# A change to a kernel

A Trainium2 kernel in Tile. Each change is traced through the code before it is run; then its result is given, and at the end why.

## The inputs

From the reference program:

~~~python
D_MODEL = 1024
BATCH = 1
SEQ = 512
DEPTH = 2
N_META = 16
D_ATTN = 512
D_REC = 512
D_MIX = D_ATTN + D_REC
ATTN_HEADS = 4
ATTN_HEAD_DIM = 64
V_HEAD_DIM = 2 * ATTN_HEAD_DIM
ROPE_DIM = ATTN_HEAD_DIM // 4
ROPE_THETA = 500000.0
REC_BLOCKS = 8
REC_BLOCK_DIM = D_REC // REC_BLOCKS
CONV_WIDTH = 4
LRU_C = 8.0
D_FF = -(-8 * D_MODEL // (3 * 256)) * 256
Q_BLOCK = 128
EPS = 1e-6
N_IN = 3 * D_ATTN + 2 * D_REC
CHUNK = 64
QBLOCK = 128
MIX_WIDTH = D_MODEL
HEAD_DIM = 64
CONV_WIDTH_2 = MIX_WIDTH // 4
CONV_K = 3
ATT_WIDTH = (MIX_WIDTH - CONV_WIDTH_2) // 2
DSA_HEADS = ATT_WIDTH // HEAD_DIM
CHK_HEADS = ATT_WIDTH // HEAD_DIM
ROPE_DIM_2 = HEAD_DIM // 4
IDX_HEADS = 8
IDX_DIM = 32
IDX_ROPE_DIM = IDX_DIM // 4
TOPK_MAX = 256
BAND_CHUNKS = 8
REL_CLIP = 128
REL_SIZE = (CHUNK - 1) + REL_CLIP + 1
MEM_LEN = 256
MEM_HEADS = 4
MEM_HEAD_DIM = D_MODEL // MEM_HEADS
D_FF_2 = 4 * D_MODEL
LN_EPS = 1e-5
ALPHA = (2.0 * DEPTH) ** 0.25
BETA = (8.0 * DEPTH) ** -0.25
def setup_inputs(seed=0):
    out = dict(first_inputs(seed))
    for name, value in second_inputs(seed + 1).items():
        if name != "x":
            out[name + "_2"] = value
    return out
def setup_inputs(seed=0):
    import zlib
    import numpy as np
    out = dict(_drawn_inputs(seed))
    spreads = {}
    factors = {'q_norm_g': 3.429, 'k_norm_g': 3.094, 'lambda_q2': 2.729, 'b_rg': 8.0, 'b_ig': 8.0}
    for name, (base, spread) in spreads.items():
        noise = np.random.default_rng([zlib.crc32(name.encode()), seed]).standard_normal(out[name].shape)
        drawn = base * np.exp(spread * noise) if base else spread * noise
        out[name] = __import__('jax').numpy.asarray(drawn.astype(out[name].dtype))
    for name, factor in factors.items():
        out[name] = (out[name] * factor).astype(out[name].dtype)
    return out
~~~

## The kernel

This version passes the check below. Parts that the changes do not touch are left out, as marked.

~~~python
import itertools
import math
from contextlib import ExitStack
import concourse.bass as bass
import concourse.tile as tile
from concourse import mybir
from concourse._compat import with_exitstack
F32 = mybir.dt.float32
F32R = mybir.dt.float32r
BF = mybir.dt.bfloat16
I32 = mybir.dt.int32
AF = mybir.ActivationFunctionType
OP = mybir.AluOpType
AX = mybir.AxisListType
D = 1024
S = 512
NM = 16
T = S + NM
FF1 = 2816
FF2 = 4096
SWAP = [i + 8 if i < 8 else i - 8 if i < 16 else i for i in range(32)]
G_MIX, G_FFN, QG, KG, SUB, CW, CB, BRG, BIG, LRU, RECG, LAM = 0, 8, 16, 17, 18, 19, 35, 39, 43, 47, 51, 55
N_PAR1 = 59
C_ID, C_BLK, C_MASK = 0, 128, 130
C_COS = C_MASK + 240
C_SIN = C_COS + T
C_INV = C_SIN + T
N_CST = C_INV + 4
LN_G, LN_B, CW2 = 0, 24, 48
N_PAR2 = 54
ALPHA = 4.0 ** 0.25
TWO_PI = (6.28125, float.fromhex("0x1.fb4p-10"), 2 * math.pi - 6.28125 - float.fromhex("0x1.fb4p-10"))
SWAP4 = [i + 4 if i < 4 else i - 4 if i < 8 else i for i in range(32)]
RSQRT = (0.7235756368277992, -0.8286977591370136, 0.7162484347877347, -0.6910104446405826)
LOW = -1e30
TAKEN = -3e38
@with_exitstack
def both_blocks(ctx: ExitStack, tc: tile.TileContext, xT, cst, par1, w1in, w1out, w1gu, w1dn, wgate,
                memT, pos, par2, rel, w2in, w2mix, w2mq, w2mkv, w2mo, w2f1, w2f2, out):
    nc = tc.nc
    consts = ctx.enter_context(tc.tile_pool(name="consts", bufs=1))
    wpool = ctx.enter_context(tc.tile_pool(name="w", bufs=1))
    res = ctx.enter_context(tc.tile_pool(name="res", bufs=1))
    psum = ctx.enter_context(tc.tile_pool(name="psum", bufs=1, space=bass.MemoryType.PSUM))
    BANKS = {"mm": 3, "sc": 2, "tr": 1, "av": 1, "bc": 1}
    EXTRA = {"mix1": None, "ff1": None, "mix2": "tr", "cross": "tr", "ff2": None}
    extra, turns = None, {}
    ALL = [(0, 264), (264, 528)]
    REAL = [(16, 528)]
    h = []
    for k in range(8):
        h.append(res.tile([128, T], F32, name=f"h{k}"))
    cs = consts.tile([128, C_COS], F32)
    ct = consts.tile([128, N_CST - C_COS], F32)
    xa = [(res.tile([128, T], F32R, name=f"xh{k}"), res.tile([128, T], F32R, name=f"xl{k}")) for k in range(8)]
    ident = cs[:, C_ID:C_ID + 128]
    blk = cs[:, C_BLK:C_BLK + 2]
    ones = consts.tile([128, 128], F32)
    nc.vector.memset(ones, 1.0 / D)
    one2 = consts.tile([128, 2], F32)
    nc.vector.memset(one2, 1.0)
    ident_b = consts.tile([128, 128], BF)
    mask_b = consts.tile([128, 240], BF)
    cos1, sin1 = ct[:, :T], ct[:, T:2 * T]
    inv = ct[:, 2 * T:]
    def f(ap):
        return ap.bitcast(F32)
    def weight(src, kt=8):
        raw = wpool.tile([128, 8, 128], F32, name="wraw", bufs=3)
        nc.sync.dma_start(raw[:, :kt], src)
        hi = wpool.tile([128, 8, 128], F32R, name="whi", bufs=3)
        nc.scalar.copy(hi[:, :kt], raw[:, :kt])
        lo = wpool.tile([128, 8, 128], F32R, name="wlo", bufs=3)
        nc.vector.tensor_sub(lo[:, :kt], raw[:, :kt], f(hi[:, :kt]))
        return hi, lo
    def mm3(ps, wh, wl, xh, xl, first, last):
        nc.tensor.matmul(ps, wh, xh, start=first, stop=False)
        nc.tensor.matmul(ps, wh, xl, start=False, stop=False)
        nc.tensor.matmul(ps, wl, xh, start=False, stop=last)
    def bank(name):
        n = turns[name] = turns.get(name, 0) + 1
        if name == extra and n % (BANKS[name] + 1) == 0:
            name = "bc"
        return psum.tile([128, 512], F32, name=name, bufs=BANKS[name])
    def share(part):
        nonlocal extra
        extra = EXTRA[part]
    def proj(w, xs, spans):
        got = []
        for a, b in spans:
            ps = bank("mm")
            for k, (xh, xl) in enumerate(xs):
                mm3(ps[:, :b - a], w[0][:, k], w[1][:, k], xh[:, a:b], xl[:, a:b], k == 0, k == len(xs) - 1)
            got.append((ps[:, :b - a], a, b))
        return got
    def split(hi, lo, x):
        nc.scalar.copy(hi, x)
        nc.vector.tensor_sub(lo, x, f(hi))
    def pieces(p, hi, lo, scale):
        nc.scalar.activation(hi, p, AF.Copy, scale=scale)
        nc.vector.scalar_tensor_tensor(lo, p, scale, f(hi), op0=OP.mult, op1=OP.subtract)
    def rsqrt(pool, v, rows, n):
        y = pool.tile([128, 16], F32, name="nwy", bufs=3)
        t = pool.tile([128, 16], F32, name="nwt", bufs=3)
        v, y, t = v[:rows, :n], y[:rows, :n], t[:rows, :n]
        nc.vector.tensor_scalar(y.bitcast(I32), v.bitcast(I32), -0.5, 1597463007.0, op0=OP.mult, op1=OP.add)
        u = pool.tile([128, 16], F32, name="nwu", bufs=3)[:rows, :n]
# ... lines 108 to 115 left out
    def rnorm(pool, xs, a, b, rhs, n, eps):
        c = rhs.shape[1]
        ch = 88 if (b - a) % 88 == 0 else 128
        J = (b - a) // ch
        ps = bank("av")
        for j in range(J):
            for e, x in enumerate(xs):
                nc.tensor.matmul(ps[:ch, 2 * j:2 * j + 2], x[:, a + ch * j:a + ch * j + ch], rhs[:, :2], start=e == 0,
                                 stop=e == len(xs) - 1)
        v = pool.tile([128, 16], F32, name="nwv", bufs=3)
        nc.vector.tensor_scalar(v[:ch, :2 * J], ps[:ch, :2 * J], 1.0 / n, eps, op0=OP.mult, op1=OP.add)
        y = rsqrt(pool, v, ch, 2 * J)
        got = []
        per = J if J * ch <= 512 else J // 2
        if rhs is blk:
            rep = pool.tile([128, 12, 64], F32, name="nrep", bufs=1)
            nc.scalar.copy(rep[:ch, :2 * J], y[:, :, None].to_broadcast([ch, 2 * J, 64]))
        for j0 in range(0, J, per):
            ps = bank("bc")
            for j in range(j0, j0 + per):
                src = rep[:ch, 2 * j:2 * j + 2].rearrange("p a b -> p (a b)") if rhs is blk else \
                    y[:, 2 * j:2 * j + 1].to_broadcast([ch, 128])
                nc.tensor.transpose(ps[:, ch * (j - j0):ch * (j - j0 + 1)], src, ident[:ch, :ch])
            got.append((ps[:, :ch * per], a + ch * j0, a + ch * (j0 + per)))
        return got
    def sumsq(pool, tiles, a, b):
        acc = pool.tile([128, T], F32, name="ss_acc", bufs=1)
        sq = pool.tile([128, T], F32, name="ss_sq", bufs=1)
        for i, t in enumerate(tiles):
            o = sq if i else acc
            nc.gpsimd.tensor_mul(o[:, a:b], t[:, a:b], t[:, a:b])
            if i:
                nc.gpsimd.tensor_add(acc[:, a:b], acc[:, a:b], sq[:, a:b])
        return [acc]
    WOUT = ((0, 1, 2, 3, 4, 5, 6, 7),)
    PAIRS = 3
    TOPK = (1, 2, 3)
    STEPS2 = ('I', 'V', 'i1', 'i2', 'i3', 'Q1', 'Q0', 'K', 'Q2', 'C0', 'd0', 'A00', 'C1', 'A01', 'p', 'A10', 'A11', 'C2', 'v0', 'd2', 'v1', 'p', 'p', 'd3', 'A20', 'd1', 'A21')
    STEPS1 = ("q01", "a0", "q2", "a1", "g01", "q3", "a2", "g2", "a3", "g3")
    QROWS = [(0, 16)] + [(16 + 128 * i, 144 + 128 * i) for i in range(4)]
    KEYS = [128, 256, 384, 512, 528]
    for l in range(2):
        share("mix1")
        lam_init = 0.8 - 0.6 * math.exp(-0.3 * l)
        late = REAL if l == 1 else ALL
        l0 = late[0][0]
        with ExitStack() as lay:
            small = lay.enter_context(tc.tile_pool(name="small", bufs=1))
            par = small.tile([128, N_PAR1], F32)
            nc.sync.dma_start(par, par1[l])
            def col(c):
                return par[:, c:c + 1]
            def prep(gain, a, b):
                for k in range(8):
                    hi, lo = xa[k]
                    nc.scalar.activation(hi[:, a:b], h[k][:, a:b], AF.Copy, scale=col(gain + k))
                    nc.vector.scalar_tensor_tensor(lo[:, a:b], h[k][:, a:b], col(gain + k), f(hi[:, a:b]),
                                                   op0=OP.mult, op1=OP.subtract)
            w0 = None
            if l == 0:
                w0 = weight(w1in[l, 12])
                for k in range(8):
                    nc.sync.dma_start(h[k], xT[k])
                nc.sync.dma_start(cs, cst[:, :C_COS])
                nc.vector.tensor_copy(ident_b, ident)
                nc.vector.tensor_copy(mask_b, cs[:, C_MASK:])
            prep(G_MIX, 0, T)
            if l == 0:
                with tc.tile_pool(name="first", bufs=1) as fp:
                    acc = fp.tile([128, T], F32)
                    for k in range(8):
                        sq = fp.tile([128, T], F32, name="sq", bufs=3)
                        nc.scalar.activation(sq if k else acc, h[k], AF.Square)
                        if k:
                            nc.vector.tensor_add(acc, acc, sq)
                    rows = rnorm(small, [acc], 0, T, one2, D, 1e-6)
            else:
                rows = rnorm(small, sumsq(small, h, 0, T), 0, T, one2, D, 1e-6)
            rbc = small.tile([128, T], F32, name="rbc", bufs=1)
            for p, a, b in rows:
                nc.scalar.copy(rbc[:, a:b], p)
            lt = small.tile([128, 8], F32)
            nc.vector.tensor_mul(lt[:, 0:1], col(LAM), col(LAM + 1))
# ... lines 199 to 205 left out
            gs = small.tile([128, 10], F32)
# ... lines 207 to 209 left out
            lc = small.tile([128, 9, 4], F32)
            L = par[:, LRU:LRU + 4]
# ... lines 212 to 226 left out
            with ExitStack() as mixer:
                actb = mixer.enter_context(tc.tile_pool(name="actb", bufs=1))
                at = mixer.enter_context(tc.tile_pool(name="at", bufs=1))
                with ExitStack() as recs:
                    rec = recs.enter_context(tc.tile_pool(name="rec", bufs=1, side="right"))
                    wg = wpool.tile([128, 8, 128], F32, name="wraw", bufs=3)
                    nc.sync.dma_start(wg, wgate[l])
                    wgh = rec.tile([128, 8, 128], F32R)
                    wgl = rec.tile([128, 8, 128], F32R)
# ... lines 236 to 239 left out
                    for i in range(4):
                        w = weight(w1in[l, 12 + i]) if i or w0 is None else w0
                        xr = rec.tile([128, T + 3], F32, name="xr", bufs=1)
# ... lines 243 to 245 left out
                        xc = rec.tile([128, T], F32, name="xc", bufs=1)
# ... lines 247 to 250 left out
                        xch = rec.tile([128, T], F32R, name="xch", bufs=1)
                        xcl = rec.tile([128, T], F32R, name="xcl", bufs=1)
                        split(xch, xcl, xc)
                        rg = rec.tile([128, T], F32, name="rg", bufs=1)
                        ig = rec.tile([128, T], F32, name="ig", bufs=1)
# ... lines 256 to 263 left out
                        d = rec.tile([128, T], F32, name="d", bufs=1)
# ... lines 265 to 273 left out
                        hh = at.tile([128, T], F32, name=f"hh{i}", bufs=1)
# ... lines 275 to 277 left out
                odd = odds.enter_context(tc.tile_pool(name="odd", bufs=1, side="right"))
                heads, mix = {}, [None] * 8
                def qkv(hd):
                    pool = at if hd % 2 == 0 else odd
                    qs = pool.tile([128, 2, T], F32R, name="qs", bufs=1)
                    k1 = pool.tile([128, 2, T], F32R, name="k1", bufs=1)
                    k2 = pool.tile([128, 2, T], F32R, name="k2", bufs=1)
                    for m, gain, spans in ((4 + hd, col(KG), ALL), (hd, gs[:, 0:1], late)):
                        w = weight(w1in[l, m])
                        raw = at.tile([128, T], F32, name="raw", bufs=3)
                        sq = at.tile([128, T], F32, name="sq", bufs=1)
# ... lines 289 to 298 left out
                        hi = at.tile([128, T], F32R, name="nh", bufs=1)
                        lo = at.tile([128, T], F32R, name="nl", bufs=1)
# ... lines 301 to 310 left out
                    raw = at.tile([128, T], F32, name="raw", bufs=3)
                    for p, a, b in proj(w, xa, ALL):
                        nc.vector.tensor_mul(raw[:, a:b], p, rbc[:, a:b])
                    vh = pool.tile([128, 5, 128], F32R, name="vh", bufs=1)
                    vl = pool.tile([128, 5, 128], F32R, name="vl", bufs=1)
# ... lines 316 to 326 left out
                def attend1(hd):
                    qs, k1, k2, vh, vl = heads[hd]
                    oT = at.tile([128, T], F32, name="oT", bufs=1)
                    sq = at.tile([128, T], F32, name="osq", bufs=1)
                    for grp in range(2):
# ... lines 332 to 334 left out
                        ath = at.tile([128, 5, 272], F32R, name="ath", bufs=1)
                        atl = at.tile([128, 5, 272], F32R, name="atl", bufs=1)
# ... lines 337 to 339 left out
                        for i in tiles:
# ... lines 341 to 345 left out
                            st = at.tile([128, 12], F32, name="st", bufs=3)
                            for c in range(2):
                                p = at.tile([128, T], F32, name="p", bufs=3)
# ... lines 349 to 396 left out
                    hi = actb.tile([128, T], F32R, name=f"bh{hd}")
                    lo = actb.tile([128, T], F32R, name=f"bl{hd}")
                    split(hi[:, l0:], lo[:, l0:], oT[:, l0:])
                    mix[hd] = hi, lo
                def gate(hd):
                    w = weight(w1in[l, 16 + hd])
                    gt = at.tile([128, T], F32, name="raw", bufs=3)
                    for p, a, b in proj(w, xa, late):
                        nc.vector.tensor_mul(gt[:, a:b], p, rbc[:, a:b])
                    nc.scalar.activation(gt[:, l0:], gt[:, l0:], AF.Gelu_apprx_tanh)
                    nc.vector.tensor_mul(hs[hd][:, l0:], hs[hd][:, l0:], gt[:, l0:])
                def recout():
                    rows = rnorm(small, sumsq(small, hs, l0, T), l0, T, one2, 512, 1e-6)
                    t2 = [at.tile([128, 2, T], F32R, name=n, bufs=1) for n in ("qs", "k1", "k2")]
                    t1 = [at.tile([128, 5, 128], F32R, name=n, bufs=1).rearrange("p a b -> p (a b)") for n in ("vh", "vl")]
                    spare = [t[:, e] for t in t2 for e in range(2)] + t1
                    for i in range(4):
                        for p, a, b in rows:
                            nc.vector.scalar_tensor_tensor(hs[i][:, a:b], hs[i][:, a:b], col(RECG + i), p, op0=OP.mult, op1=OP.mult)
                        hi, lo = spare[2 * i], spare[2 * i + 1]
                        split(hi[:, l0:T], lo[:, l0:T], hs[i][:, l0:])
                        mix[4 + i] = hi, lo
                def w_out(ks):
                    for m in range(8):
                        w = weight(w1out[l, m])
                        for a, b in late:
                            ps = bank("mm")
                            for k in ks:
                                mm3(ps[:, :b - a], w[0][:, k], w[1][:, k], mix[k][0][:, a:b], mix[k][1][:, a:b], k == ks[0],
                                    k == ks[-1])
                            nc.vector.tensor_add(h[m][:, a:b], h[m][:, a:b], ps[:, :b - a])
# ... lines 428 to 434 left out
            with ExitStack() as ffn:
                share("ff1")
                ff = ffn.enter_context(tc.tile_pool(name="ff", bufs=1))
                prep(G_FFN, l0, T)
                r2 = small.tile([128, T], F32, name="rbc", bufs=1)
                for p, a, b in rnorm(small, sumsq(small, h, l0, T), l0, T, one2, D, 1e-6):
                    nc.scalar.copy(r2[:, a:b], p)
                f0 = 0
                for nf in (8, 7, 7):
                    ys = []
                    for i in range(nf):
                        wg_ = weight(w1gu[l, 2 * (f0 + i)])
                        sg = ff.tile([128, T], F32, name="sg", bufs=3)
                        for p, a, b in proj(wg_, xa, late):
                            nc.vector.tensor_mul(sg[:, a:b], p, r2[:, a:b])
                        nc.scalar.activation(sg[:, l0:], sg[:, l0:], AF.Silu)
                        wu_ = weight(w1gu[l, 2 * (f0 + i) + 1])
                        su = ff.tile([128, T], F32, name="su", bufs=3)
                        for p, a, b in proj(wu_, xa, late):
                            nc.vector.tensor_mul(su[:, a:b], p, r2[:, a:b])
                        nc.vector.tensor_mul(su[:, l0:], su[:, l0:], sg[:, l0:])
                        hi = ff.tile([128, T], F32R, name=f"yh{i}")
                        lo = ff.tile([128, T], F32R, name=f"yl{i}")
                        split(hi[:, l0:], lo[:, l0:], su[:, l0:])
                        ys.append((hi, lo))
                    for m in range(8):
                        w = weight(w1dn[l, m, :, f0:f0 + nf], nf)
                        for p, a, b in proj(w, ys, late):
                            nc.vector.tensor_add(h[m][:, a:b], h[m][:, a:b], p)
                    f0 += nf
    FULL = [(0, S)]
    HALF = [(0, 256), (256, 512)]
    QT = [(128 * i, 128 * i + 128) for i in range(4)]
    x2 = [(hi[:, :S], lo[:, :S]) for hi, lo in xa]
    def X(k, a, b):
        return h[k][:, NM + a:NM + b]
    def phase(nm, w, xs, evac, head=0, tail=0, after=None):
        def one(ms, spans):
            ws = {}
            for sp in spans:
                for m in ms:
                    if m not in ws:
                        ws[m] = weight(w(m))
                    for p, a, b in proj(ws[m], xs, [sp]):
                        evac(m, p, a, b)
                if after and ms and ms[-1] == nm - 1:
                    after(*sp)
        one(list(range(head)), HALF)
        for m in range(head, nm - tail):
            one([m], FULL)
        one(list(range(nm - tail, nm)), HALF)
    with ExitStack() as blk2:
        sm = blk2.enter_context(tc.tile_pool(name="sm", bufs=1))
        tabs = []
        with tc.tile_pool(name="tab", bufs=1) as tb:
            halfpi = tb.tile([128, 1], F32)
            nc.vector.memset(halfpi, math.pi / 2)
            pi = tb.tile([128, S], I32)
            nc.sync.dma_start(pi, bass.AP(tensor=pos.tensor, offset=pos.offset, ap=[[0, 128], [1, S]]))
            pf = tb.tile([128, S], F32)
            nc.vector.tensor_copy(pf, pi)
            for n in range(2):
                ang = tb.tile([128, S], F32, name="ang")
                tn = tb.tile([128, S], F32, name="tn")
                if n:
                    co = sm.tile([128, S], F32, name="co")
                    si = sm.tile([128, S], F32, name="si")
                else:
                    co, si = cos1[:, :S], sin1[:, :S]
                nc.vector.tensor_scalar(ang, pf, inv[:, 2 * n:2 * n + 1], None, op0=OP.mult)
# ... lines 505 to 512 left out
                nc.scalar.activation(co, ang, AF.Sin, bias=halfpi, scale=-1.0)
                tabs.append((co, si))
        def parts(pool, name, shape=None, **kw):
            return (pool.tile(shape or [128, S], F32R, name=name + "h", **kw),
                    pool.tile(shape or [128, S], F32R, name=name + "l", **kw))
        def rope(p, a, b, tab, swap):
            co, si = tab
            t = sm.tile([128, S], F32, name="rt", bufs=1)
            u = sm.tile([128, S], F32, name="ru", bufs=1)
            nc.vector.stream_shuffle(t[:, a:b], p, swap)
            nc.vector.tensor_mul(u[:, a:b], p, co[:, a:b])
            nc.gpsimd.tensor_mul(t[:, a:b], t[:, a:b], si[:, a:b])
            nc.vector.tensor_add(u[:, a:b], u[:, a:b], t[:, a:b])
            return u[:, a:b]
        class Norm:
            def __init__(self, pool, g, b, xs, store=False):
                self.pool, self.g, self.b, self.xs, self.store = pool, g, b, xs, store
                self.acc = pool.tile([128, S], F32, name="acc")
            def add(self, m, p, a, b, first=True, last=True):
                if first:
                    nc.vector.scalar_tensor_tensor(X(m, a, b), X(m, a, b), ALPHA, p, op0=OP.mult, op1=OP.add)
                else:
                    nc.vector.tensor_add(X(m, a, b), X(m, a, b), p)
                if last:
                    if m == 0:
                        nc.gpsimd.tensor_copy(self.acc[:, a:b], X(m, a, b))
                    else:
                        nc.gpsimd.tensor_add(self.acc[:, a:b], self.acc[:, a:b], X(m, a, b))
            def finish(self, a, b):
# ... lines 542 to 545 left out
                for k in range(8):
                    nc.vector.tensor_sub(X(k, a, b), X(k, a, b), mu)
                    sq = self.pool.tile([128, 256], F32, name=f"nsq{k}")
                    nc.scalar.activation(sq, X(k, a, b), AF.Square)
                    if k % 2 and k < 2 * PAIRS:
                        nc.gpsimd.tensor_add(sq, sq, pairs.pop())
                    pairs.append(sq)
                (rs, _, _), = rnorm(sm, pairs, 0, n, one2, D, 1e-5)
                for k in range(8):
                    bias = par[:, self.b + k:self.b + k + 1]
                    nc.vector.scalar_tensor_tensor(X(k, a, b), X(k, a, b), par[:, self.g + k:self.g + k + 1], rs,
                                                   op0=OP.mult, op1=OP.mult)
                    if self.xs:
                        hi, lo = self.xs[k]
                        nc.scalar.activation(hi[:, a:b], X(k, a, b), AF.Identity, bias=bias)
                        nc.vector.scalar_tensor_tensor(lo[:, a:b], X(k, a, b), bias, f(hi[:, a:b]), op0=OP.add, op1=OP.subtract)
                for k in range(8):
                    nc.scalar.activation(X(k, a, b), X(k, a, b), AF.Identity, bias=par[:, self.b + k:self.b + k + 1])
                    if self.store:
                        nc.sync.dma_start(out[k][:, a:b], X(k, a, b))
        for k in range(8):
            split(x2[k][0], x2[k][1], X(k, 0, S))
        for l in range(2):
            par = sm.tile([128, N_PAR2], F32, name="par2", bufs=2)
            nc.sync.dma_start(par, par2[l])
            share("mix2")
            keep = ExitStack()
            mixp = keep.enter_context(tc.tile_pool(name="mixp", bufs=1, side="right"))
            mixb = parts(mixp, "mb", [128, 6, S])
            mix = [None, None] + [(mixb[0][:, k], mixb[1][:, k]) for k in range(6)]
            with ExitStack() as mixer:
                mx = mixer.enter_context(tc.tile_pool(name="mx", bufs=1))
                dq = mx.tile([128, 6, S], F32R, name="dq")
                dk = parts(mx, "dk")
                dvv = parts(mx, "dvv", [128, 4, 128])
                iw = mx.tile([128, 4, 8], F32, name="iw")
                sc = [mx.tile([128, QT[i][1]], F32, name=f"isc{i}") for i in range(4)]
# ... lines 583 to 585 left out
                idx = idxs.enter_context(tc.tile_pool(name="idx", bufs=1, side="right"))
                iq = idx.tile([128, 8, S], F32R, name="iq")
                ik = idx.tile([128, S], F32R, name="ik")
                nat, chk, ch = {}, {}, None
                def win(m):
                    return w2in[l, m]
                def natural():
                    return parts(mx, "n", bufs=1)
                def transposed(raw, n):
                    ps = bank("tr")
                    for j in range(4):
                        nc.tensor.transpose(ps[:, 128 * j:128 * j + n], raw[:n, QT[j][0]:QT[j][1]], ident[:n, :n])
                    return ps.rearrange("p (j c) -> p j c", j=4)
                def attend(ps, nk, bias, dst):
                    st = mx.tile([128, 4], F32, name="st", bufs=4)
                    p = mx.tile([128, S + 2], F32, name="p", bufs=2)
                    nc.vector.tensor_tensor_reduce(p[:, :nk], ps[:, :nk], bias, scale=-1.0, scalar=3.4e38, op0=OP.add,
                                                   op1=OP.min, accum_out=st[:, 0:1])
                    nc.scalar.activation(p[:, :nk], p[:, :nk], AF.Exp, bias=st[:, 0:1], scale=-1.0, accum_out=st[:, 1:2])
                    nc.vector.reciprocal(st[:, 2:3], st[:, 1:2])
                    nc.scalar.activation(p[:, :nk], p[:, :nk], AF.Copy, scale=st[:, 2:3])
                    turn(p, nk, dst)
                def turn(p, nk, dst):
                    ps = bank("tr")
                    for j in range(nk // 128):
                        nc.tensor.transpose(ps[:, 128 * j:128 * j + 128], p[:, 128 * j:128 * j + 128], ident)
                    split(dst[0], dst[1], ps[:, :nk].rearrange("p (j c) -> p j c", c=128))
                def scores(q, k1, k2, n):
                    ps = bank("sc")
                    n = max(n, 256)
                    nc.tensor.matmul(ps[:, :n], q, k1[:, :n], start=True, stop=False)
                    nc.tensor.matmul(ps[:, :n], q, k2[:, :n], start=False, stop=True)
                    return ps
                def index_in(m, p, a, b):
                    u = rope(p, a, b, tabs[1], SWAP4)
                    if a == 0:
                        nat[m] = natural()
                    hi, lo = nat[m][0][:, a:b], nat[m][1][:, a:b]
                    if m < 2:
                        split(hi, lo, u)
                        for e in range(4):
                            for o, t in ((0, hi), (32, lo), (64, hi), (96, lo)):
                                nc.sync.dma_start(f(iq[o:o + 32, 4 * m + e, a:b]), f(t[32 * e:32 * e + 32]))
                    else:
                        nc.scalar.copy(hi, u)
                        nc.scalar.copy(ik[:64, a:b], u[:64])
                        nc.vector.tensor_sub(ik[64:, a:b], u[64:], f(hi[64:]))
                def I():
                    phase(3, win, x2, index_in)
                def V():
                    w = weight(win(3))
                    raw = sm.tile([128, S], F32, name="rt", bufs=1)
                    for p, a, b in proj(w, x2, FULL):
                        nc.scalar.copy(raw[:72], p[:72])
                    p3 = transposed(raw, 72)
                    for o in (0, 64):
                        split(dvv[0][:, :, o:o + 64], dvv[1][:, :, o:o + 64], p3[:, :, :64])
                    nc.vector.tensor_scalar(iw, p3[:, :, 64:72], 8.0 ** -0.5, None, op0=OP.mult)
                def indexer(i):
                    q0, q1 = QT[i]
                    for hd in range(8):
                        ps = bank("sc")
                        nc.tensor.matmul(ps[:, :q1], iq[:, hd, q0:q1], ik[:, :q1], start=True, stop=True)
                        rl = mx.tile([128, S + 2], F32, name="p", bufs=2)
                        nc.scalar.activation(rl[:, :q1], ps[:, :q1], AF.Relu)
                        if hd:
                            nc.vector.scalar_tensor_tensor(sc[i][:, :q1], rl[:, :q1], iw[:, i, hd:hd + 1], sc[i][:, :q1],
                                                           op0=OP.mult, op1=OP.add)
                        else:
                            nc.vector.tensor_scalar(sc[i][:, :q1], rl[:, :q1], iw[:, i, 0:1], None, op0=OP.mult)
                    nc.gpsimd.memset(sc[i][:64, q1 - 64:q1], LOW)
                def topk(i):
                    n = QT[i][1]
                    for r in range(16):
                        m8 = mx.tile([128, 8], F32, name="m8", bufs=4)
                        nc.vector.max(m8, sc[i][:, :n])
                        nc.vector.match_replace(sc[i][:, :n], m8, sc[i][:, :n], TAKEN)
                        if r % 4 == 3:
                            yield
                    nc.vector.tensor_scalar(sc[i][:, :n], sc[i][:, :n], TAKEN / 2, LOW, op0=OP.is_gt, op1=OP.mult)
                    ready.add(i)
                    yield
                ready = {0}
                bg = itertools.chain(*(topk(i) for i in TOPK))
                def stack(dst, hi, lo):
                    for e in range(2):
                        nc.sync.dma_start(f(dst[e][:64]), f(hi[64 * e:64 * e + 64]))
                        nc.sync.dma_start(f(dst[e][64:]), f(lo[64 * e:64 * e + 64]))
                def K():
                    w = weight(win(4))
                    for p, a, b in proj(w, x2, FULL):
                        split(dk[0], dk[1], rope(p, a, b, tabs[0], SWAP))
                def Q(k):
                    w = weight(win(5 + k))
                    for p, a, b in proj(w, x2, FULL):
                        hi, lo = natural()
                        pieces(rope(p, a, b, tabs[0], SWAP), hi, lo, 0.125)
                        stack([dq[:, 2 * k], dq[:, 2 * k + 1]], hi, lo)
                def dsa(i):
                    while i not in ready:
                        next(bg)
                    q0, q1 = QT[i]
                    for par_ in range(2):
                        r = slice(64 * par_, 64 * par_ + 64)
                        aT = parts(mx, "da", [128, 4, 3, 128])
                        for n in range(3):
                            ps = scores(dq[:, 2 * n + par_, q0:q1], dk[0], dk[1], q1)
                            attend(ps, q1, sc[i][:, :q1], (aT[0][:, :i + 1, n], aT[1][:, :i + 1, n]))
                        ps = bank("av")
                        for j in range(i + 1):
                            mm3(ps[:, :384], dvv[0][:, j], dvv[1][:, j], aT[0][:, j], aT[1][:, j], j == 0, j == i)
                        p3 = ps[r, :384].rearrange("p (n c) -> p n c", n=3)
                        split(mixb[0][r, 0:3, q0:q1], mixb[1][r, 0:3, q0:q1], p3)
                def open_ch():
                    idxs.close()
                    return keep.enter_context(tc.tile_pool(name="ch", bufs=1, side="right"))
                def C(pr):
                    ks = [[ch.tile([128, S], F32R, name=n, bufs=3) for n in ("ck1", "ck2", "cq")] for e in range(2)]
                    w = weight(win(8 + 3 * pr))
                    for p, a, b in proj(w, x2, FULL):
                        hi, lo = natural()
                        split(hi, lo, p)
                        stack([ks[0][0], ks[1][0]], hi, hi)
                        stack([ks[0][1], ks[1][1]], lo, lo)
                    w = weight(win(9 + 3 * pr))
                    for p, a, b in proj(w, x2, FULL):
                        hi, lo = natural()
                        pieces(p, hi, lo, 0.125)
                        stack([ks[0][2], ks[1][2]], hi, lo)
                    w = weight(win(10 + 3 * pr))
                    raw = sm.tile([128, S], F32, name="rt", bufs=1)
                    for p, a, b in proj(w, x2, FULL):
                        nc.scalar.copy(raw, p)
                    cv = parts(mx, "cv", [128, 4, 128], bufs=2)
                    split(cv[0], cv[1], transposed(raw, 128))
                    chk[pr] = ks, cv
                def A(pr, e):
# ... lines 723 to 725 left out
                    bt = mx.tile([128, S], F32, name="bt", bufs=1)
                    nc.sync.dma_start(bt, rel[l, 2 * pr + e])
                    nc.gpsimd.memset(bt[:64, S - 64:], LOW)
                    for g in range(2):
                        aT = parts(mx, "ca", [128, 4, 256], bufs=1)
                        kts = 2 * g + 2
                        for t in aT:
                            nc.gpsimd.memset(f(t[:, kts - 1, 0:128]), 0.0)
                        for z in range(2):
                            i = 2 * g + z
                            q0, q1 = QT[i]
                            ps = scores(q[:, q0:q1], k1, k2, q1)
                            attend(ps, q1, bt[:, S - q1:], [t[:, :i + 1, 128 * z:128 * z + 128] for t in aT])
                            next(bg, None)
                        ps = bank("av")
                        for j in range(kts):
                            mm3(ps[:, :256], cv[0][:, j], cv[1][:, j], aT[0][:, j], aT[1][:, j], j == 0, j == kts - 1)
                        o = slice(256 * g, 256 * g + 256)
                        split(mixb[0][r, 3 + pr, o], mixb[1][r, 3 + pr, o], ps[r, :256])
                def conv(n):
                    u = mx.tile([128, S + 2], F32, name="p", bufs=2)
                    y = sm.tile([128, S], F32, name="rt", bufs=1)
                    nc.gpsimd.memset(u[:, :2], 0.0)
                    w = weight(win(17 + 3 * n))
                    for p, a, b in proj(w, x2, FULL):
                        nc.scalar.copy(u[:, 2:], p)
                    w = weight(win(18 + 3 * n))
                    for p, a, b in proj(w, x2, FULL):
                        nc.vector.tensor_mul(u[:, 2:], u[:, 2:], p)
                    nc.vector.tensor_scalar(y, u[:, 0:S], par[:, CW2 + n:CW2 + n + 1], None, op0=OP.mult)
                    for j in (1, 2):
                        nc.vector.scalar_tensor_tensor(y, u[:, j:j + S], par[:, CW2 + 2 * j + n:CW2 + 2 * j + n + 1], y,
                                                       op0=OP.mult, op1=OP.add)
                    w = weight(win(19 + 3 * n))
                    for p, a, b in proj(w, x2, FULL):
                        nc.vector.tensor_mul(y, y, p)
                    mix[n] = [ch.tile([128, S], F32R, name=t, bufs=3) for t in (("ck1", "ck2") if n else ("cq", "ck2"))]
                    split(mix[n][0], mix[n][1], y)
                run = {"I": I, "V": V, "i": indexer, "K": K, "Q": Q, "d": dsa, "C": C, "A": A, "v": conv,
                       "p": lambda: next(bg, None)}
                for step in STEPS2:
                    if step[0] in "CAv" and ch is None:
                        ch = open_ch()
                    run[step[0]](*(int(c) for c in step[1:]))
            share("cross")
            cross = ExitStack()
            kvp = cross.enter_context(tc.tile_pool(name="kvp", bufs=1))
            mems = ExitStack()
            mp = mems.enter_context(tc.tile_pool(name="mp", bufs=1))
            ln = Norm(mp, LN_G, LN_B, x2)
            phase(8, lambda m: w2mix[l, m], mix, ln.add, tail=3, after=ln.finish)
            mem = [parts(mp, f"mem{k}", [128, 256]) for k in range(8)]
            for k in range(8):
                mr = kvp.tile([128, 256], F32, name="mr", bufs=2)
                nc.sync.dma_start(mr, memT[k])
                split(mem[k][0], mem[k][1], mr)
            mk = [parts(kvp, f"mk{k}", [128, 256]) for k in range(8)]
            mv = parts(kvp, "mv", [128, 2, D])
            for m in range(8):
                w = weight(w2mkv[l, m])
                for p, a, b in proj(w, mem, [(0, 256)]):
                    split(mk[m][0], mk[m][1], p)
            for c in range(4):
                pss = [bank("mm")[:, :256] for _ in range(2)]
                for e in range(2):
                    w = [t.rearrange("p a b -> p (a b)").rearrange("p (a b) -> p a b", b=256) for t in weight(w2mkv[l, 8 + 2 * c + e])]
                    for j, ps in enumerate(pss):
                        for k in range(4):
# ... lines 794 to 796 left out
                for j, ps in enumerate(pss):
                    o = slice(256 * c, 256 * c + 256)
                    split(mv[0][:, j, o], mv[1][:, j, o], ps)
            mems.close()
            keep.close()
            with cross:
                cr = cross.enter_context(tc.tile_pool(name="cr", bufs=1))
                mop = cross.enter_context(tc.tile_pool(name="mop", bufs=1, side="right"))
                mo = [parts(mop, f"mo{k}") for k in range(8)]
                def heads(m, p, a, b):
                    if m % 2 == 0 and a == 0:
                        qs[m] = parts(cr, "mq0", bufs=2)
                        qs[m + 1] = parts(cr, "mq1", bufs=2)
                    pieces(p, qs[m][0][:, a:b], qs[m][1][:, a:b], 1.0 / 16)
                    if m % 2 and b == S:
                        head_(m // 2)
                def head_(hd):
                    aT = parts(cr, "ma", [128, 2, S])
                    for i in range(4):
# ... lines 816 to 820 left out
                        st = cr.tile([128, 4], F32, name="st", bufs=4)
                        p = cr.tile([128, 256], F32, name="p", bufs=3)
# ... lines 823 to 827 left out
                    for e in range(2):
                        ps = bank("av")
                        o = slice(256 * hd + 128 * e, 256 * hd + 128 * e + 128)
                        for j in range(2):
                            mm3(ps, mv[0][:, j, o], mv[1][:, j, o], aT[0][:, j], aT[1][:, j], j == 0, j == 1)
                        split(mo[2 * hd + e][0], mo[2 * hd + e][1], ps)
                qs = {}
                phase(8, lambda m: w2mq[l, m], x2, heads, head=2)
                ln = Norm(mop, LN_G + 8, LN_B + 8, x2)
                phase(8, lambda m: w2mo[l, m], mo, ln.add, tail=3, after=ln.finish)
            with ExitStack() as ffn:
                share("ff2")
                ff = ffn.enter_context(tc.tile_pool(name="ff", bufs=1))
                ln = Norm(ff, LN_G + 16, LN_B + 16, x2 if l == 0 else None, l == 1)
                for part in range(4):
                    ys = [parts(ff, f"y{i}") for i in range(8)]
                    def up(m, p, a, b):
                        r = ff.tile([128, S], F32, name="r", bufs=3)
                        nc.scalar.activation(r[:, a:b], p, AF.Relu)
                        nc.gpsimd.tensor_mul(r[:, a:b], r[:, a:b], r[:, a:b])
                        split(ys[m][0][:, a:b], ys[m][1][:, a:b], r[:, a:b])
# ... lines 849 to 852 left out
def _tiles(w):
    import numpy as np
    L, K, N = w.shape
    return np.ascontiguousarray(w.reshape(L, K // 128, 128, N // 128, 128).transpose(0, 3, 2, 1, 4))
def _values(w):
    import numpy as np
    L, K, N = w.shape
    return np.ascontiguousarray(w.reshape(L, 2, 4, 128, N // 256, 256).transpose(0, 4, 1, 3, 2, 5)).reshape(L, N // 128, 128, 8, 128)
def _cols(v, n):
    L = v.shape[0]
    return v.reshape(L, n, 128).transpose(0, 2, 1)
def _second_in(w):
    import numpy as np
    offs = np.cumsum((0, 256, 256, 256, 384, 64, 64, 256, 32, 8, 384, 384, 384))
    cb, cc, ch, dq, dk, dv, iq, ik, iw, cq, ck, cv = (w[:, :, a:b] for a, b in zip(offs[:-1], offs[1:]))
    got = [iq, ik, ik, ik, ik, dv, iw, np.zeros((2, D, 56), w.dtype), dk, dk, dq]
    for p in range(3):
        got += [t[:, :, 128 * p:128 * p + 128] for t in (ck, cq, cv)]
    for p in range(2):
        got += [t[:, :, 128 * p:128 * p + 128] for t in (cc, ch, cb)]
    return np.concatenate(got, 2)
def kernel(**inputs):
# ... lines 875 to 936 left out
    for name, a in arrays.items():
        args.append(nc.dram_tensor(name, a.shape, mybir.dt.from_np(a.dtype), kind="ExternalInput").ap())
    args.append(nc.dram_tensor("out_0_dram", (8, 128, S), F32, kind="ExternalOutput").ap())
# ... lines 940 to 945 left out
~~~

## The check

Each version is built for the chip and then run in the instruction-level simulator with its race detector on. The run must end, and the outputs must be finite and agree with the reference within bounds. A version can fail by a data race, a semaphore race, a deadlock, NaN or inf, wrong values, a read of memory that it has not written, or a refusal by the build. The simulator fills memory that was never written with NaN and refuses most reads of bytes that still belong to an earlier tile. Tile gives a tile its slot at its first write; tiles of one tag take their slots in the order in which the code first writes them, while other ready work may be reordered; a deadlock over slots is found when the kernel is built.

## Change 1, to the kernel above

~~~diff
--- before.py
+++ after.py
@@ -148,7 +148,7 @@
                 nc.gpsimd.tensor_add(acc[:, a:b], acc[:, a:b], sq[:, a:b])
         return [acc]
     WOUT = ((0, 1, 2, 3, 4, 5, 6, 7),)
-    PAIRS = 3
+    PAIRS, HEADI = 4, 3
     TOPK = (1, 2, 3)
     STEPS2 = ('I', 'V', 'i1', 'i2', 'i3', 'Q1', 'Q0', 'K', 'Q2', 'C0', 'd0', 'A00', 'C1', 'A01', 'p', 'A10', 'A11', 'C2', 'v0', 'd2', 'v1', 'p', 'p', 'd3', 'A20', 'd1', 'A21')
     STEPS1 = ("q01", "a0", "q2", "a1", "g01", "q3", "a2", "g2", "a3", "g3")
@@ -623,15 +623,15 @@
                     hi, lo = nat[m][0][:, a:b], nat[m][1][:, a:b]
                     if m < 2:
                         split(hi, lo, u)
-                        for e in range(4):
-                            for o, t in ((0, hi), (32, lo), (64, hi), (96, lo)):
-                                nc.sync.dma_start(f(iq[o:o + 32, 4 * m + e, a:b]), f(t[32 * e:32 * e + 32]))
+                        for e in range(4) if b == S else ():
+                            for o, t in ((0, nat[m][0]), (32, nat[m][1]), (64, nat[m][0]), (96, nat[m][1])):
+                                nc.sync.dma_start(f(iq[o:o + 32, 4 * m + e]), f(t[32 * e:32 * e + 32]))
                     else:
                         nc.scalar.copy(hi, u)
                         nc.scalar.copy(ik[:64, a:b], u[:64])
                         nc.vector.tensor_sub(ik[64:, a:b], u[64:], f(hi[64:]))
                 def I():
-                    phase(3, win, x2, index_in)
+                    phase(3, win, x2, index_in, head=HEADI)
                 def V():
                     w = weight(win(3))
                     raw = sm.tile([128, S], F32, name="rt", bufs=1)
@@ -773,7 +773,7 @@
             mems = ExitStack()
             mp = mems.enter_context(tc.tile_pool(name="mp", bufs=1))
             ln = Norm(mp, LN_G, LN_B, x2)
-            phase(8, lambda m: w2mix[l, m], mix, ln.add, tail=3, after=ln.finish)
+            phase(8, lambda m: w2mix[l, m], mix, ln.add, tail=2, after=ln.finish)
             mem = [parts(mp, f"mem{k}", [128, 256]) for k in range(8)]
             for k in range(8):
                 mr = kvp.tile([128, 256], F32, name="mr", bufs=2)
~~~

### Trace

1. Hunks in the diff's order.
 - `PAIRS, HEADI = 4, 3`: `PAIRS` bounds the pairing of squares in `Norm.finish`; `HEADI` is new.
 - `index_in`: the DMAs into `iq` run only when `b == S`, and move all 512 columns of `nat[m][0]` and `nat[m][1]` (tags "nh", "nl" in `mx`).
 - `I()`: `phase(3, win, x2, index_in, head=HEADI)`, so three projections run in halves, using tags "whi"/"wlo", bank "mm", and "rt"/"ru".
 - The mixer output phase uses `tail=2` in place of 3.

2. `PAIRS`. `if k % 2 and k < 2 * PAIRS` now also holds at k=7. At k=1, `pairs.pop()` returns the square of k=0, and the sum is appended. The same happens at k=3, 5 and 7, so the list ends with 4 entries instead of 5. Each was written by the Square activation before the GpSimd add, and the operands are SBUF tiles, which GpSimd may access. The sum over 8 squares is unchanged. Part of `finish` is left out, but these lines close the point.

3. `tail=2`. The phase runs `one([m], FULL)` for m=0..5, then `one([6, 7], HALF)`. Column coverage is [0,256) and [256,512) for both m. `ms[-1] == nm - 1` is 7 == 7, so `after` fires once per half, after m=7. Two weights are held across the halves, below the 3 slots of "whi". This closes.

4. DMA content. Are all columns written before the DMA of the second half? `nat[m]` is made at `a == 0`, its columns 0:256 are split in half 0 and 256:512 in half 1, and then `b == S` lets the DMAs run. The destination `iq[o:o + 32, 4 * m + e]` is [32, 512], as is the source `t[32 * e:32 * e + 32]`. Values and shapes agree, provided that the tile survives both halves.

5. Loop order under `head=3`. `one([0, 1, 2], HALF)` has `for sp in spans` outside `for m in ms`. The calls run (m0,0:256), (m1,0:256), (m2,0:256), (m0,256:512), (m1,256:512), (m2,256:512). Before, `head=0` finished each m with one FULL call. Weights: three live pairs in 3 slots each, all first written in half 0 and reused in half 1. No fourth weight is needed inside this phase, so weights close. "mm" has 3 banks, each released once its rope has read it.

6. Is there room for three `nat` tiles alive at once? `natural()` returns `parts(mx, "n", bufs=1)`, so tags "nh" and "nl" have one slot each. Call 1 writes `nat[0]`. Call 2 creates `nat[1]` with the same tags, and its first write, `split(hi, lo, u)`, needs the slot. The slot is released only after every accessor of `nat[0]`. These include the split in call 4 and the 16 DMAs gated by `b == S`, which come after it.

7. Could the scheduler run call 4 before call 2's split, and so free the slot? Call 4 has other operands, so the question is whether its path is free. It calls `rope`, which takes `t` with name "rt", bufs=1, and `u` with name "ru", bufs=1. Tiles of one tag are first written in code order, so "ru" goes to calls 1, 2, 3, 4.
 - Call 2's `u` can be written once call 1's has been read. It is released only when call 2's split has read it, and that split writes `nat[1]`.
 - Call 3's `u` waits for that release, and is itself read by `nc.scalar.copy(hi, u)` into `nat[2]`, which needs "nh" after `nat[1]`.
 - Call 4's `u` waits for call 3's.

 So call 4's split waits for the `nat[1]` write, while the `nat[1]` write waits for call 4's split. The cycle holds whichever ready work is reordered, and no other "ru" or "nh" slot exists to break it.

8. Does anything earlier in the build stop it first? The DMA shapes are legal partition slices, with 32-row starts on dim 0 as the Trainium skill's SBUF page requires. No tile is added or enlarged, so space does not grow. No other fault stands before the cycle.

9. Weighing. `PAIRS`, `tail=2` and the 512-column DMAs are sound by themselves. `HEADI = 3` keeps `nat[0]`, `nat[1]` and `nat[2]` alive together over one-slot tags, and the one-slot "ru" tag bars reordering out of it. The cycle is certain on every schedule in the first `I` step, and slot cycles are found when the kernel is built. The forecast is a deadlock.

Verdict before the run: it deadlocks (chance of passing: 3 in 100).

### Result

The version deadlocked.

~~~text
DeadlockException: Deadlock detected!
Tile cah_13712 (needed by I-13714, InstMemset from kernel.py::733) is waiting for a slot of tag 'cah' (without tag= or offset=, a tile's tag is its name) of pool 'mx' (bufs=1); all of that tag's slots are held by cah_13648.
Tile cal_13713 (needed by I-13715, InstMemset from kernel.py::733) is waiting for a slot of tag 'cal' (without tag= or offset=, a tile's tag is its name) of pool 'mx' (bufs=1); all of that tag's slots are held by cal_13649.
Tile bt_13916 (needed by I-13917, InstDMACopy from kernel.py::727) is waiting for a slot of tag 'bt' (without tag= or offset=, a tile's tag is its name) of pool 'mx' (bufs=1); all of that tag's slots are held by bt_13645.
Tile nh_12899 (needed by I-12901, InstTensorCopy from kernel.py::97) is waiting for a slot of tag 'nh' (without tag= or offset=, a tile's tag is its name) of pool 'mx' (bufs=1); all of that tag's slots are held by nh_12858.
Tile ru_12935 (needed by I-12937, InstTensorTensor from kernel.py::523) is waiting for a slot of tag 'ru' (without tag= or offset=, a tile's tag is its name) of pool 'sm' (bufs=1); all of that tag's slots are held by ru_12894.
Tile rt_12970 (needed by I-12972, InstStreamShuffle from kernel.py::522) is waiting for a slot of tag 'rt' (without tag= or offset=, a tile's tag is its name) of pool 'sm' (bufs=1); all of that tag's slots are held by rt_12934.
Tile mm_13043 (needed by I-13044, InstMatmult from kernel.py::77) is waiting for a slot of tag 'mm' (without tag= or offset=, a tile's tag is its name) of pool 'psum' (bufs=3); all of that tag's slots are held by mm_12909, mm_12945, mm_12994.
Tile whi_13290 (needed by I-13291, InstTensorCopy from kernel.py::72) is waiting for a slot of tag 'whi' (without tag= or offset=, a tile's tag is its name) of pool 'w' (bufs=3); all of that tag's slots are held by whi_12905, whi_13079, whi_13245.
[cut]
~~~

## Trying a fix

Steps 6 and 7 found it: `nh_12899` is `nat[1]`, waiting on `nat[0]`'s `nh_12858`; `ru_12935` and `rt_12970` are calls 3 and 4, stuck behind it. Three pairs need three slots; tag "cv", unused until `C`, lends two. The message is cut.

~~~diff
--- before.py
+++ after.py
@@ -620,5 +620,5 @@
                     u = rope(p, a, b, tabs[1], SWAP4)
                     if a == 0:
-                        nat[m] = natural()
+                        nat[m] = parts(mx, "cv", bufs=2) if m < 2 else natural()
                     hi, lo = nat[m][0][:, a:b], nat[m][1][:, a:b]
                     if m < 2:
~~~

`nat[0]` and `nat[1]` take the two "cv" slots and `nat[2]` the "n" slot, so no call in `I` waits for a later one. The space total should stay: [128, 512] and [128, 4, 128] are both 2048 bytes per partition. `C0` and `C1` wait only for the DMAs into `iq`, which end without them. What remains is a second fault that the early deadlock hid, perhaps in `tail=2` or `PAIRS`; that seems unlikely. Chance of passing: 88 in 100.

The patched version passed the check.

The patched version passed, but was not run on a chip. The run confirms that `I` builds with `nat[0]`, `nat[1]` and `nat[2]` alive at once. "Three pairs need three slots" holds for the high tiles only: `index_in` never writes the low tile of `nat[2]`, so two low tiles need slots. The patch cures the fault and keeps all of the change. It gives up a little freedom: the first "cv" writes now wait for the lent slots. "`C0` and `C1` wait only for the DMAs into `iq`" holds for "cv" slots alone; both also wait for `natural()`'s "n" slot.

## Why change 1 failed

The deciding rule is that a tag's slot is freed only after the last use of its tile, and that tiles of one tag are first written in code order. It comes from the stated slot order together with `bufs=1` in `natural()`. Before the change, `phase(3, win, x2, index_in)` finished each m in one `FULL` call, so every pair had its last use before the next was written.

On a chip. The build stops while the instructions are being ordered, so no program exists and nothing reaches a chip.

The trace in hindsight. Steps 6 and 7 decided it: one slot for each tag of `natural()`, and one-slot scratch tags in code order. The message adds that call 4 stops already at "rt", before it reaches "ru"; the cycle is the same.

Step 8 is false in "with 32-row starts on dim 0 as the Trainium skill's SBUF page requires": the rule of that page is that a compute engine takes an operand's partitions from dim 0 alone, and the 32-row starts are the choice of the code's own slices, `iq[o:o + 32, 4 * m + e]` and `t[32 * e:32 * e + 32]`. The verdict did not rest on it.

The counts hold on recount: 16 DMAs, 4 entries in `pairs` instead of 5, and `FULL` for m=0 to 5 with `tail=2`. Step 2 leaned partly on `finish`, of which some lines are left out. The first build stopped and so tested neither `PAIRS` nor `tail=2`; the patched version passed with both in place, together with the 512-column DMAs, and no run tested `PAIRS` or `tail=2` alone.

To carry over. When a change of loop order moves the last use of a tile behind later first writes of its tag, as when a phase runs several projections half by half, count how many tiles of each tag stay alive together against its `bufs`, and check whether scratch tags used in the same calls, here the one-slot "rt" and "ru", block the later use that would release them.
